# A change to a kernel

A Trainium2 kernel in Tile. Each change is traced through the code before it is run; then its result is given, and at the end why.

## The inputs

From the reference program:

~~~python
D_MODEL = 1024
BATCH = 1
SEQ = 512
DEPTH = 2
HEAD_DIM = 64
SB_HEADS = 8
SB_WIDTH = SB_HEADS * HEAD_DIM
NSA_HEADS = 8
NSA_KV_HEADS = 2
NSA_GROUP = NSA_HEADS // NSA_KV_HEADS
NSA_WIDTH = NSA_HEADS * HEAD_DIM
NSA_KV_WIDTH = NSA_KV_HEADS * HEAD_DIM
NSA_BRANCHES = 3
CMP_LEN = 32
CMP_STRIDE = 16
CMP_HIDDEN = 256
SEL_BLOCK = 64
SEL_TOP_N = 8
WINDOW = 512
Q_BLOCK = 128
ROPE_THETA = 10000.0
NORM_EPS = 1e-6
FORCED_BONUS = 1e4
NEG_INF = -1e30
IN_SPLITS = (SB_WIDTH, SB_WIDTH, SB_WIDTH, SB_WIDTH,
             NSA_WIDTH,
             NSA_KV_WIDTH, NSA_KV_WIDTH,
             NSA_KV_WIDTH, NSA_KV_WIDTH,
             NSA_KV_WIDTH, NSA_KV_WIDTH,
             NSA_BRANCHES * NSA_HEADS,
             NSA_WIDTH,
             D_MODEL, D_MODEL)
N_IN = 4 * SB_WIDTH + NSA_WIDTH + 6 * NSA_KV_WIDTH + NSA_BRANCHES * NSA_HEADS + NSA_WIDTH + 2 * D_MODEL
kernel_name = 'hybrid_stickbreak_nsa_block'
_drawn_inputs = setup_inputs
def setup_inputs(seed: int = 0) -> dict:
    key = jax.random.key(seed)
    ks = jax.random.split(key, 14)
    f32 = jnp.float32
    x = jax.random.normal(ks[0], (BATCH, SEQ, D_MODEL), f32)
    offsets = jax.random.randint(ks[1], (BATCH, 1), 0, SEQ, dtype=jnp.int32)
    positions = (jnp.arange(SEQ, dtype=jnp.int32)[None, :] + offsets).astype(jnp.int32)
    norm_g = 1.0 + 0.02 * jax.random.normal(ks[2], (DEPTH, D_MODEL), f32)
    w_in = jax.random.normal(ks[3], (DEPTH, D_MODEL, N_IN), f32) * D_MODEL ** -0.5
    q_norm_g = 1.0 + 0.02 * jax.random.normal(ks[4], (DEPTH, HEAD_DIM), f32)
    k_norm_g = 1.0 + 0.02 * jax.random.normal(ks[5], (DEPTH, NSA_BRANCHES, HEAD_DIM), f32)
    cmp_pe = 0.1 * jax.random.normal(ks[6], (DEPTH, 2, CMP_LEN, HEAD_DIM), f32)
    cmp_w1 = jax.random.normal(ks[7], (DEPTH, 2, CMP_LEN * HEAD_DIM, CMP_HIDDEN), f32) * (CMP_LEN * HEAD_DIM) ** -0.5
    cmp_b1 = 0.01 * jax.random.normal(ks[8], (DEPTH, 2, CMP_HIDDEN), f32)
    cmp_w2 = jax.random.normal(ks[9], (DEPTH, 2, CMP_HIDDEN, HEAD_DIM), f32) * CMP_HIDDEN ** -0.5
    w_up_a = jax.random.normal(ks[10], (DEPTH, SB_WIDTH, D_MODEL), f32) * SB_WIDTH ** -0.5
    w_up_b = jax.random.normal(ks[11], (DEPTH, NSA_WIDTH, D_MODEL), f32) * NSA_WIDTH ** -0.5
    w_out = jax.random.normal(ks[12], (DEPTH, D_MODEL, D_MODEL), f32) * D_MODEL ** -0.5
    return {'x': x, 'positions': positions, 'norm_g': norm_g, 'w_in': w_in,
            'q_norm_g': q_norm_g, 'k_norm_g': k_norm_g, 'cmp_pe': cmp_pe,
            'cmp_w1': cmp_w1, 'cmp_b1': cmp_b1, 'cmp_w2': cmp_w2,
            'w_up_a': w_up_a, 'w_up_b': w_up_b, 'w_out': w_out}
def setup_inputs(seed=0):
    import zlib
    import numpy as np
    out = dict(_drawn_inputs(seed))
    spreads = {}
    factors = {'norm_g': 5.504, 'q_norm_g': 8.0, 'k_norm_g': 8.0, 'cmp_pe': 4.383, 'cmp_b1': 8.0}
    for name, (base, spread) in spreads.items():
        noise = np.random.default_rng([zlib.crc32(name.encode()), seed]).standard_normal(out[name].shape)
        drawn = base * np.exp(spread * noise) if base else spread * noise
        out[name] = __import__('jax').numpy.asarray(drawn.astype(out[name].dtype))
    for name, factor in factors.items():
        out[name] = (out[name] * factor).astype(out[name].dtype)
    return out
~~~

## The kernel

This version passes the check below. Parts that the changes do not touch are left out, as marked.

~~~python
import heapq
import math
from collections import deque
from contextlib import ExitStack
import numpy as np
import concourse.bass as bass
import concourse.tile as tile
from concourse import mybir
from concourse._compat import with_exitstack
from concourse.masks import make_identity
F32 = mybir.dt.float32
F32R = mybir.dt.float32r
BF16 = mybir.dt.bfloat16
I32 = mybir.dt.int32
AF = mybir.ActivationFunctionType
ALU = mybir.AluOpType
AX = mybir.AxisListType
PSUM = bass.MemoryType.PSUM
P = 128
S = 512
D = 1024
KD = D // P
NT = S // P
DEPTH = 2
NIN = 5912
HD = 64
C_SQ, C_SK, C_SV, C_SZ, C_NQ = 0, 512, 1024, 1536, 2048
C_KC, C_VC, C_KS, C_VS, C_KW, C_VW = 2560, 2688, 2816, 2944, 3072, 3200
C_NG, C_NZ, C_GA, C_GB = 3328, 3352, 3864, 4888
NCMP = 31
EPS = 1e-6
NEG = -1e30
VN = 280
PRIO = 300
FIRST_R = 6
N_WARM = (3, 2, 2, 3)
LAT = {'norm': 5.0, 'mlp_t': 6.5, 'mlp_w2': 3.5, 'mlp_k': 16.0, 'sb0': 3.0, 'sb': 4.5, 'ang': 1.5, 'sin': 0.5}
PRIO_SB = 600
PRIO_EV = 900
X_GAP = (3.5, 3.4)
Y_GAP = 1.5
Y_LAT = (8.5, 8.0, 8.0, 10.0)
N_GATE = 13
@with_exitstack
def kernel_body(
    ctx: ExitStack,
    tc: tile.TileContext,
    x: bass.AP,
    positions: bass.AP,
# ... lines 50 to 63 left out
):
    nc = tc.nc
    V, A, T, G = nc.vector, nc.scalar, nc.tensor, nc.gpsimd
    ctx.enter_context(tc.manual_schedule(engines={mybir.EngineType.PE}))
    cp = ctx.enter_context(tc.tile_pool(name="cp", bufs=1))
    hp = ctx.enter_context(tc.tile_pool(name="hp", bufs=KD))
    wraw = ctx.enter_context(tc.tile_pool(name="wraw", bufs=4))
    wsp = ctx.enter_context(tc.tile_pool(name="wsp", bufs=3))
    zp = ctx.enter_context(tc.tile_pool(name="zp", bufs=1))
    gp = ctx.enter_context(tc.tile_pool(name="gp", bufs=1))
    wk = ctx.enter_context(tc.tile_pool(name="wk", bufs=6))
    ps = ctx.enter_context(tc.tile_pool(name="ps", bufs=1, space=PSUM))
    dram = ctx.enter_context(tc.tile_pool(name="dr", bufs=1, space=bass.MemoryType.DRAM))
    def bank(tag, bufs):
        return ps.tile([P, 512], F32, tag=tag, name=tag, bufs=bufs)
    def acc_bank():
        return bank("acc", 2)
    def s_bank():
        return bank("S", 4)
    def o_bank():
        return bank("o", 1)
    def t_bank():
        return bank("tp", 1)
    gin = cp.tile([16, P], F32, name="gin")
    nc.scalar.dma_start(gin, norm_g.rearrange("l (k p) -> (l k) p", p=P))
    cst = cp.tile([P, 34], F32, name="cst")
    nc.scalar.dma_start(cst, consts_in)
    mpos_i = cp.tile([HD, 32], I32, name="mpos_i")
# ... lines 92 to 95 left out
    identf = cp.tile([P, P], F32, name="identf")
    make_identity(nc, identf)
    identb = cp.tile([P, P], BF16, name="identb")
    V.tensor_copy(identb, identf)
    onesf = cp.tile([P, P], F32, name="onesf")
    V.memset(onesf, 1.0)
    eps_t = cp.tile([P, 1], F32, name="eps_t")
    V.memset(eps_t, EPS)
    halfpi = cp.tile([P, 1], F32, name="halfpi")
    V.memset(halfpi, math.pi / 2)
    xs = [dram.tile([KD, P, S], F32, name=f"xs{l}") for l in range(depth)]
    r_bc = cp.tile([P, S], F32, name="r_bc")
    r_col = cp.tile([P, NT], F32, name="r_col")
    cols = cp.tile([P, 32], F32, name="cols")
    with tc.high_priority(offset=3000):
        pt = t_bank()
# ... lines 112 to 115 left out
    def order(ins, before):
        tc.add_manual_dep(ins.ins, before.ins.name,
                          mybir.DependencyInfo(mybir.DependencyClass.NoSync, mybir.DependencyReason.DATA),
                          reason="table order")
    def load_table(name, after=()):
        ld = tc.keep_in_program_order(A.preload_act_table_set(name))
        for i in after:
            order(ld, i)
        return ld
    def load_exp_ln(after=()):
        return load_table("natural_log_exp_and_others", after)
    lns, exps, sigs = deque(maxlen=10), deque(maxlen=10), deque(maxlen=2)
    def act_ln(dst, src, **kw):
        lns.append(act_exp(dst, src, AF.Ln, **kw))
    def sigmoid_exp_ln(dst, src):
        A.activation(dst, src, AF.Abs)
        A.activation(dst, dst, AF.Exp, scale=-1.0)
        act_ln(dst, dst, bias=1.0)
        V.scalar_tensor_tensor(dst, src, 0.0, dst, op0=ALU.min, op1=ALU.subtract)
        A.activation(dst, dst, AF.Exp)
    def copy_pool(dst, src):
        G.tensor_scalar(dst, src, 1.0, 0.0, op0=ALU.mult, op1=ALU.add)
    blk = cp.tile([P, P], F32, name="blk")
# ... lines 139 to 141 left out
    nones = cp.tile([P, P], F32R, name="nones")
    V.tensor_scalar(nones, onesf, -1.0, None, op0=ALU.mult)
    scr = wk.tile([P, P], F32, tag="wk", name="scr")
    G.affine_select(scr, onesf, pattern=[[-1, P]], compare_op=ALU.is_ge, fill=0.0, base=0, channel_multiplier=1)
    ntri = cp.tile([P, P], F32R, name="ntri")
    V.tensor_scalar(ntri, scr, -1.0, None, op0=ALU.mult)
    zero = wk.tile([P, P], F32, tag="wk", name="zero")
    V.memset(zero, 0.0)
    mk_sb = cp.tile([P, P], F32, name="mk_sb")
    V.memset(mk_sb, -NEG)
    G.affine_select(mk_sb, mk_sb, pattern=[[1, P]], compare_op=ALU.is_gt, fill=NEG, base=0, channel_multiplier=-1)
    mk_n = cp.tile([P, 2, P], BF16, name="mk_n")
    mtmp2 = wk.tile([P, P], F32, tag="wk", name="mtmp2")
# ... lines 155 to 157 left out
    mk_c = cp.tile([P, NT, 32], F32, name="mk_c")
# ... lines 159 to 163 left out
    valid = cp.tile([P, NT], F32, name="valid")
# ... lines 165 to 170 left out
    MAGIC = 12582912.0
    def reduce_angle(ang, kt):
        V.tensor_scalar(kt, ang, 1.0 / (2 * math.pi), MAGIC, op0=ALU.mult, op1=ALU.add)
        V.tensor_scalar(kt, kt, MAGIC, None, op0=ALU.subtract)
        for c in (C1, C2, C3):
            V.scalar_tensor_tensor(ang, kt, -c, ang, op0=ALU.mult, op1=ALU.add)
        V.tensor_scalar(ang, ang, -3.1415925, 3.1415925, op0=ALU.max, op1=ALU.min)
    cos_t = cp.tile([P, S], F32, name="cos_t")
    sin_t = cp.tile([P, S], F32, name="sin_t")
    cos_m = cp.tile([HD, 32], F32, name="cos_m")
    sin_m = cp.tile([HD, 32], F32, name="sin_m")
    pe_t = cp.tile([P, DEPTH, 2, 32], F32, name="pe_t")
    vcz = cp.tile([P, 2, P], F32, name="vcz")
# ... lines 184 to 187 left out
    def act_exp(dst, src, func, **kw):
        ins = A.activation(dst, src, func, **kw)
        if sin_tab.n > 0:
            sin_tab.n -= 1
            order(ins, sin_tab.load)
        return ins
    def angles_load():
        pos_i = wk.tile([P, S], I32, tag="wk", name="pos_i")
        nc.sync.dma_start(pos_i, positions[0:1, :].to_broadcast([P, S]))
        pc.later(LAT["ang"], lambda: angles_reduce(pos_i))
    def angles_reduce(pos_i):
        V.tensor_copy(sin_t, pos_i)
        V.tensor_scalar(sin_t, sin_t, cst[:, 0:1], None, op0=ALU.mult)
        reduce_angle(sin_t, cos_t)
        V.tensor_copy(sin_m, mpos_i)
        mp1 = cp.tile([HD, 1], F32, name="mp1")
        V.tensor_reduce(mp1, sin_m, axis=AX.X, op=ALU.add)
        V.tensor_scalar(mp1, mp1, 1.0 / 32, None, op0=ALU.mult)
        V.tensor_scalar(sin_m, cst[:HD, 2:34], mp1, None, op0=ALU.mult)
        reduce_angle(sin_m, cos_m)
        pc.later(LAT["sin"], angles_sin)
    def angles_sin():
        A.activation(cos_t, sin_t, AF.Abs)
        A.activation(cos_m, sin_m, AF.Abs)
        sins = [A.activation(cos_t, cos_t, AF.Sin, bias=halfpi, scale=-1.0),
                A.activation(sin_t, sin_t, AF.Sin, scale=cst[:, 1:2]),
                A.activation(cos_m, cos_m, AF.Sin, bias=halfpi[:HD], scale=-1.0),
                A.activation(sin_m, sin_m, AF.Sin)]
        for i in sins:
            for j in lns:
                order(i, j)
        sin_tab.load, sin_tab.n = load_exp_ln(sins), 8
    def finish_r(hs):
        pr = t_bank()
        T.matmul(pr, onesf, hs.ssq, start=True, stop=True)
        y0 = wk.tile([P, S], F32, tag="wk", name="ry0")
        yy = wk.tile([P, S], F32, tag="wk", name="ryy")
# ... lines 225 to 227 left out
        vv = wk.tile([P, S], F32, tag="wk", name="rvv")
# ... lines 229 to 232 left out
    def finish_r_col():
        pt = t_bank()
        for i in range(NT):
            T.transpose(pt[:, i * 2:i * 2 + 1], r_bc[0:1, i * P:(i + 1) * P], identf[0:1, 0:1])
        V.tensor_copy(r_col, pt[:, 0:2 * NT].rearrange("p (i t) -> p i t", t=2)[:, :, 0])
    def split_x(hs, l, k, xk):
        hh = hp.tile([P, S], F32R, tag="hh", name="hh")
        hl = hp.tile([P, S], F32R, tag="hl", name="hl")
        gc = cols[:, l * KD + k:l * KD + k + 1]
        A.activation(hh, xk, AF.Copy, scale=gc)
        V.scalar_tensor_tensor(hl, xk, gc, hh.bitcast(F32), op0=ALU.mult, op1=ALU.subtract)
        hs.hh.append(hh)
        hs.hl.append(hl)
    def x_block(hs, l, k, xk):
        G.dma_start(xs[l][k], xk)
        sq = wk.tile([P, S], F32, tag="wk", name="xsq")
        if k == 0:
            A.activation(hs.ssq, xk, AF.Square)
        else:
            A.activation(sq, xk, AF.Square)
            V.tensor_add(hs.ssq, hs.ssq, sq)
        split_x(hs, l, k, xk)
    def new_h():
        hs = H()
        hs.hh, hs.hl = [], []
        hs.ssq = cp.tile([P, S], F32, tag="ssq", name="ssq")
        return hs
    class Pacer:
        def __init__(self):
            self.now = 0.0
            self.seq = 0
            self.due = []
            self.fill = deque()
        def tick(self, us):
            self.now += us
        def later(self, us, fn):
            self.seq += 1
            heapq.heappush(self.due, (self.now + us, self.seq, fn))
        def run_due(self, force=False):
            while self.due and (force or self.due[0][0] <= self.now):
                heapq.heappop(self.due)[2]()
                force = False
        def step(self):
            self.run_due()
            if self.fill:
                if next(self.fill[0], "end") == "end":
                    self.fill.popleft()
                return True
            if self.due:
                self.run_due(force=True)
                return True
            return False
        def pump(self, us):
            end = self.now + us
            while self.now < end and self.fill:
                self.step()
        def until(self, cond):
            while not cond():
                assert self.step()
        def drain(self):
            while self.step():
                pass
    pc = Pacer()
    def mm(out, lhsT, rhs, start, stop, us, **kw):
        T.matmul(out, lhsT, rhs, start=start, stop=stop, **kw)
        pc.tick(us)
    def tr(out, in_, ident):
        T.transpose(out, in_, ident)
        pc.tick(0.11)
    W = H()
    W.plan, W.raw, W.split, W.i, W.ahead, W.first = [], {}, {}, 0, 3, 3
    def w_load(i):
        key = W.plan[i]
        kind, l = key[0], key[1]
        raw = wraw.tile([P, 1120], F32, tag="raw", name="raw")
# ... lines 308 to 341 left out
    def w_split(i):
# ... lines 343 to 347 left out
        hi = wsp.tile([P, 1120], F32R, tag="hi", name="whi")[:, :n].rearrange("p (k c) -> p k c", k=rv.shape[1])
        lo = wsp.tile([P, 1120], F32R, tag="lo", name="wlo")[:, :n].rearrange("p (k c) -> p k c", k=rv.shape[1])
# ... lines 350 to 354 left out
    def w_ahead(i):
        for j in range(i, min(i + 4, len(W.plan))):
            if j not in W.raw:
                w_load(j)
        for j in range(i, min(i + W.ahead, len(W.plan))):
            if j not in W.split:
                w_split(j)
    def w_get(*key):
        i = W.i
        assert W.plan[i] == key, (W.plan[i], key)
        W.i += 1
        w_ahead(i)
        return W.split[i]
    def gemm_k(po, wh, wl, ah, al):
        n = len(ah)
        for k in range(n):
            mm(po, wh[:, k], ah[k], k == 0, False, 0.216)
            mm(po, wl[:, k], ah[k], False, False, 0.216)
            mm(po, wh[:, k], al[k], False, k == n - 1, 0.216)
    def gemm(po, wh, wl, ah, al):
        n = len(ah)
        for k in range(n):
            mm(po, wh[:, k], ah[k], k == 0, False, 0.216)
            yield
            mm(po, wh[:, k], al[k], False, False, 0.216)
            yield
        for k in range(n):
            mm(po, wl[:, k], ah[k], False, k == n - 1, 0.216)
            yield
    def proj(l, kind, c):
        wh, wl = w_get(kind, l, c)
        po = acc_bank()
        yield from gemm(po, wh, wl, hs.hh, hs.hl)
        return po
    def proj_tok(l, pieces, evac):
# ... lines 390 to 392 left out
        for i in range(NT):
            po = acc_bank()
            sl = slice(i * P, (i + 1) * P)
            for k in range(KD):
                wh, wl = (h0, h1)[k // 4]
                hh, hl = hs.hh[k][:, sl], hs.hl[k][:, sl]
                mm(po[:, :n], hh, wh[:, k % 4], k == 0, False, 0.113)
                mm(po[:, :n], hh, wl[:, k % 4], False, False, 0.113)
                mm(po[:, :n], hl, wh[:, k % 4], False, k == KD - 1, 0.113)
                yield
            evac(i, po)
    def wkt(name):
        return wk.tile([P, S], F32, tag="wk", name=name)
    def norm_rope(po, gcol, copy, done):
        xq = wkt("xq")
        sq = wkt("sq")
        with tc.high_priority(offset=PRIO_EV):
            V.tensor_mul(xq, po, r_bc)
            A.activation(sq, xq, AF.Square)
        def rest():
            pm = t_bank()
            mm(pm, blk, sq, True, True, 0.86)
            y0 = wkt("y0")
            vv = sq
            with tc.high_priority(offset=PRIO):
                act_ln(y0, pm, bias=eps_t)
# ... lines 419 to 432 left out
            V.tensor_add(rot, xq, rot)
            done(rot)
        pc.later(LAT["norm"], rest)
    def stack_q(X, q):
        for g in range(2):
            a, b = slice(g * HD, (g + 1) * HD), slice((1 - g) * HD, (2 - g) * HD)
            A.activation(X[a, g], q[a], AF.Copy)
            V.tensor_sub(X[b, g], q[a], X[a, g].bitcast(F32))
    VS_P = [((C_SV + c * 256, 256),) for c in range(2)]
    VN_P = ((C_VS, 128), (C_VW, 152))
    def sb_plan(l, j):
        return [("col", l, C_SQ + j * P), ("col", l, C_SK + j * P)]
    def tok_plan(l, p):
        return [("tok", l, p, 0), ("tok", l, p, 1)]
    X_FILL = [('q', 0), ('sq', 1), ('sk', 1), ('sq', 2), ('sk', 2), ('cmp', 0), ('q', 1), ('mlp', 0), ('vs', 1), ('mlp', 1), ('sq', 3), ('sk', 3), ('k', 0), ('mlp', 2), ('q', 2), ('mlp', 3), ('k', 1), ('q', 3), ('vn', 0)]
    Y_FILL = [("z", 0), ("g", 0), ("g", 1), ("g", 2), ("g", 3), ("z", 1), ("g", 4), ("g", 5), ("z", 2),
              ("g", 6), ("g", 7), ("z", 3)] + [("g", a) for a in range(8, N_GATE)]
    G_TAGS = [("gv", 4), ("sph0", 2), ("spl0", 2), ("e", 2), ("w", 2), ("sK2", 2), ("gx", 2)]
    def gate_col(a):
        return (C_GA, C_GB)[a % 2] + a // 2 * P
    def g_tile(tag, dt=F32, n=S):
        return gp.tile([P, n], dt, tag=tag, name=tag, bufs=dict(G_TAGS)[tag])
    def fill_plan(l, kind, a):
        if kind == "vs":
            return tok_plan(l, VS_P[a])
        if kind == "vn":
            return tok_plan(l, VN_P)
        if kind == "mlp":
            return [("w1", l, 0, a), ("w1", l, 1, a)]
        if kind == "cmp":
            return [("col", l, C_KC), ("col", l, C_VC)]
        if kind == "z":
            return [("col", l, C_SZ + a * P), ("pair", l, C_NZ + a * HD)]
        if kind == "q":
            return [("pair", l, C_NQ + a * HD)]
        return [("col", l, {"sq": C_SQ + a * P, "sk": C_SK + a * P, "k": (C_KS, C_KW)[a % 2],
                            "g": gate_col(a)}[kind])]
    for l in range(depth):
        W.plan += sb_plan(l, 0) + tok_plan(l, VS_P[0])
        for kind, a in X_FILL:
            W.plan += fill_plan(l, kind, a)
        for kind, a in Y_FILL:
# ... lines 475 to 479 left out
    x_sb = [zp.tile([P, D], F32, tag=f"y{i}", name=f"x_sb{i}") for i in range(NT)]
# ... lines 481 to 484 left out
    ssc = cp.tile([P, 4, 2 * NT], F32, name="ssc")
    keep = tc.keep_in_program_order
    def first_sq(i):
        with tc.high_priority(offset=3000):
            xv = x_sb[i].rearrange("p (h s) -> p h s", h=2)
            keep(A.activation(g_tile("gx"), xv[:, 0], AF.Square, accum_out=ssc[:, 0, 2 * i:2 * i + 1]))
            keep(V.scalar_tensor_tensor(g_tile("gx"), xv[:, 1], 1.0, xv[:, 1], op0=ALU.mult, op1=ALU.mult,
                                        accum_out=ssc[:, 0, 2 * i + 1:2 * i + 2]))
    def first_tr(ks):
        pos = [s_bank() for _ in ks]
        for i in range(NT):
            if len(ks) > 1:
                for _ in range(N_WARM[i]):
                    T.matmul(warm[:, :P], onesf, onesf, start=True, stop=True)
            for po, k in zip(pos, ks):
                tr(po[:, i * P:(i + 1) * P], x_sb[i][:, k * P:(k + 1) * P], identf)
        return pos
    first_xk = []
    def first_x(k, po):
        xk = g_tile(("e", "w", "sph0", "spl0")[k % 4])
        hh = hp.tile([P, S], F32R, tag="hh", name="hh")
        hl = hp.tile([P, S], F32R, tag="hl", name="hl")
        gc = cols[:, k:k + 1]
        with tc.high_priority(offset=3000):
            keep(A.copy(xk, po))
            G.tensor_scalar(hh, xk, gc, 0.0, op0=ALU.mult, op1=ALU.add)
            keep(V.scalar_tensor_tensor(hl, xk, gc, hh.bitcast(F32), op0=ALU.mult, op1=ALU.subtract))
        first_xk.append(xk)
        hs.hh.append(hh)
        hs.hl.append(hl)
    def first_r():
# ... lines 516 to 526 left out
        for i in range(NT):
            dg = wk.tile([P, P], F32, tag="wk", name="dg")
# ... lines 529 to 531 left out
    def first_r_bc(dgs):
        po = t_bank()
        for i in range(NT):
            mm(po[:, i * P:(i + 1) * P], onesf, dgs[i], True, True, 0.214)
        A.copy(r_bc, po)
    def first_pe():
        smin = wk.tile([8, 2, HD], F32, tag="wk", name="smin")
        pein = wk.tile([P, 2, HD], F32, tag="wk", name="pein")
# ... lines 540 to 543 left out
        def first_pe_t():
            pt = t_bank()
            T.transpose(pt[:, 0:P], pein.rearrange("p a d -> p (a d)"), identf)
            T.transpose(pt[:, P:P + 8], smin.rearrange("p a d -> p (a d)"), identf[0:8, 0:8])
            V.tensor_copy(pe_t.rearrange("p l a c -> p (l a c)"), pt[:, 0:P])
            V.tensor_scalar(cols[:, 16:18], pt[:, P:P + 2], -1.0 / 16, None, op0=ALU.mult)
            V.tensor_scalar(cols[:, 18:24], pt[:, P + 2:P + 8], -0.5, None, op0=ALU.mult)
        pc.later(8.0, first_pe_t)
    for l in range(depth):
        yt = [None] * 4
        last = l == depth - 1
        with ExitStack() as lc:
            at = lc.enter_context(tc.tile_pool(name=f"at{l}", bufs=1, reuse_waits="tile"))
            sb_in, n_in, n_q = {}, {}, {}
            done = set()
            kN1 = [at.tile([P, NT, 2, P], F32R, name=f"kN1{g}") for g in range(2)]
            kN2 = at.tile([P, NT, 2, P], F32R, name="kN2")
            vN = at.tile([P, NT, VN], F32, name="vN")
            w2t = at.tile([P, 2, 2, HD], F32, name="w2t")
            gkc = at.tile([HD, HD], F32, name="gkc")
            kC = at.tile([P, 2, 2, 32], F32R, name="kC")
            f_t = [zp.tile([P, 8, P], F32, tag=f"y{2 + hf}", name=f"f_t{hf}") for hf in range(2)]
            f_v = [f.rearrange("p k (a g c) -> p k a g c", a=2, g=2) for f in f_t]
            def prep_vs(c):
                def evac_s(i, po):
                    with tc.high_priority(offset=PRIO_EV):
                        V.tensor_scalar(vS[i][:, c * 256:(c + 1) * 256], po[:, :256], r_col[:, i:i + 1], None,
                                        op0=ALU.mult)
                yield from proj_tok(l, VS_P[c], evac_s)
                done.add(("vs", c))
            def prep_vn():
                def evac_n(i, po):
                    with tc.high_priority(offset=PRIO_EV):
                        A.activation(vN[:, i], po[:, :VN], AF.Copy, scale=r_col[:, i:i + 1])
                yield from proj_tok(l, VN_P, evac_n)
                vg = wk.tile([P, NT, VN - 256], F32, tag="wk", name="vg")
                V.tensor_copy(vg, vN[:, :, 256:])
                sigmoid_exp_ln(vN[:, :, 256:], vg)
                done.add("vn")
            def prep_cmp():
                for f in f_v:
# ... lines 585 to 601 left out
            def prep_k(b):
                po = yield from proj(l, "col", (C_KS, C_KW)[b])
                def fin(kk):
                    kv = kk.rearrange("p (i k) -> p i k", i=NT)
                    for g in range(2):
                        gs = slice(g * HD, (g + 1) * HD)
                        A.activation(kN1[g][gs, :, b], kv[gs], AF.Copy)
                        V.tensor_copy(kN1[g][(1 - g) * HD:(2 - g) * HD, :, b], kv[gs])
                        V.tensor_sub(kN2[gs, :, b], kv[gs], kN1[g][gs, :, b].bitcast(F32))
                    done.add(("k", b))
                norm_rope(po, cols[:, 18 + 3 * l + 1 + b:18 + 3 * l + 2 + b], A.copy, fin)
            mlp = H()
            def prep_mlp(q):
                wm = [w_get("w1", l, a, q) for a in range(2)]
                if q == 0:
                    mlp.u = at.tile([P, 256], F32, name="mlp_u")
                    b1t = wk.tile([P, 256], F32, tag="wk", name="b1t")
                    for a in range(2):
                        nc.sync.dma_start(b1t[a * HD:(a + 1) * HD], cmp_b1[l, a:a + 1].to_broadcast([HD, 256]))
                        nc.sync.dma_start(w2t[:, a], cmp_w2[l, a].rearrange("(t p) d -> p t d", p=P))
                    nc.sync.dma_start(gkc, k_norm_g[l, 0:1].to_broadcast([HD, HD]))
                    mlp.acc = b1t
                po = acc_bank()
                for k in range(4):
                    kc = q * 4 + k
                    for a in range(2):
                        mm(po[a * HD:(a + 1) * HD, :256], f_t[kc // 8][:, kc % 8, a * HD:(a + 1) * HD],
                           wm[a][:, k], k == 0, k == 3, 0.44)
                        yield
                with tc.high_priority(offset=PRIO_EV):
                    V.tensor_add(mlp.u, po[:, :256], mlp.acc)
                mlp.acc = mlp.u
                if q == 3:
                    mlp_act()
            def mlp_act():
                with tc.high_priority(offset=PRIO_SB):
                    u1 = mlp.u
                    s1 = g_tile("e", n=256)
                    sigmoid_exp_ln(s1, u1)
                    V.tensor_mul(u1, u1, s1)
                    pc.later(LAT["mlp_t"], lambda: mlp_t(u1))
            def mlp_t(u1):
                with tc.high_priority(offset=PRIO_SB):
                    pt = t_bank()
                    for t in range(2):
                        tr(pt[:, t * P:(t + 1) * P], u1[:, t * P:(t + 1) * P], identf)
                    ht = g_tile("w", n=256).rearrange("p (t c) -> p t c", t=2)
                    V.tensor_copy(ht.rearrange("p t c -> p (t c)"), pt[:, :256])
                    hv2 = g_tile("w", n=256).rearrange("p (t a c) -> p t a c", t=2, a=2)
                    for t in range(2):
                        V.tensor_copy(hv2[:, t], ht[:, t:t + 1, HD:P].to_broadcast([P, 2, HD]))
                    pc.later(LAT["mlp_w2"], lambda: mlp_w2(ht, hv2))
            def mlp_w2(ht, hv2):
                with tc.high_priority(offset=PRIO_SB):
                    pt = t_bank()
                    for t in range(2):
                        mm(pt[0:HD, 0:HD], ht[:, t, 0:HD], w2t[:, 0, t], t == 0, t == 1, 0.2, skip_group_check=True)
                    for t in range(2):
                        mm(pt[:, HD:P], hv2[:, t].rearrange("p a c -> p (a c)"), w2t[:, 1, t], False, t == 1, 0.2,
                           skip_group_check=True)
                    kc_t = at.tile([HD, HD], F32, name="kc_t")
                    V.tensor_copy(kc_t, pt[0:HD, 0:HD])
                    for i2 in range(2):
                        for g in range(2):
                            rs = slice(i2 * HD + g * 32, i2 * HD + g * 32 + 32)
                            V.tensor_copy(vcz[rs, i2, g * HD:(g + 1) * HD], pt[rs, HD:P])
                    ksq = at.tile([HD, HD], F32, name="ksq")
                    ksv = at.tile([HD, 4], F32, name="ksv")
                    A.activation(ksq, kc_t, AF.Square, accum_out=ksv[:, 0:1])
                    V.tensor_scalar(ksv[:, 0:1], ksv[:, 0:1], 1.0 / HD, EPS, op0=ALU.mult, op1=ALU.add)
                    A.activation(ksv[:, 1:2], ksv[:, 0:1], AF.Ln)
# ... lines 673 to 678 left out
                    kr = at.tile([HD, 2, HD], F32, name="kr")
# ... lines 680 to 685 left out
                    V.tensor_copy(kr[:, 1], kr[:, 0])
                    pc.later(LAT["mlp_k"], lambda: mlp_k(kr))
            def mlp_k(kr):
                with tc.high_priority(offset=PRIO_SB):
                    pt = t_bank()
                    tr(pt[:, 0:HD], kr.rearrange("p a d -> p (a d)"), identf[0:HD, 0:HD])
                    ptv = pt[:, 0:HD].rearrange("p (g c) -> p g c", g=2)
                    A.activation(kC[:, :, 0], ptv, AF.Copy)
                    for g in range(2):
                        a, b = slice(g * HD, (g + 1) * HD), slice((1 - g) * HD, (2 - g) * HD)
                        V.tensor_sub(kC[a, g, 1], ptv[a, g], kC[a, g, 0].bitcast(F32))
                        V.memset(kC[b, g, 1].bitcast(F32), 0.0)
                    done.add("cmp")
            def sb_tiles(j):
                R = H()
                R.sX = px.tile([P, 2, S], F32R, tag="sX", name="sX", bufs=2)
                R.sK1 = px.tile([P, 2, S], F32R, tag="sK1", name="sK1", bufs=2)
                R.sK2 = g_tile("sK2", F32R)
                return R
            def sb_evac_q(R, po):
                q = wkt("q")
                with tc.high_priority(offset=PRIO_EV):
                    V.scalar_tensor_tensor(q, po, 0.125, r_bc, op0=ALU.mult, op1=ALU.mult)
                    stack_q(R.sX, q)
            def sb_evac_k(R, po):
                kk = wkt("kk")
                with tc.high_priority(offset=PRIO_EV):
                    V.tensor_mul(kk, po, r_bc)
                    for g in range(2):
                        gs = slice(g * HD, (g + 1) * HD)
                        A.activation(R.sK1[gs, g], kk[gs], AF.Copy)
                        V.tensor_copy(R.sK1[(1 - g) * HD:(2 - g) * HD, g], kk[gs])
                        V.tensor_sub(R.sK2[gs], kk[gs], R.sK1[gs, g].bitcast(F32))
            def proj_sbq(j):
                sb_in[j] = sb_tiles(j)
                po = yield from proj(l, "col", C_SQ + j * P)
                sb_evac_q(sb_in[j], po)
            def proj_sbk(j):
                po = yield from proj(l, "col", C_SK + j * P)
                sb_evac_k(sb_in[j], po)
                pc.later(LAT["sb"], lambda: done.add(("sb", j)))
            def set_nX(j, q):
                nX = at.tile([P, 2, S], F32R, tag="nX", name="nX", bufs=2)
                stack_q(nX, q)
                n_in[j] = nX
            def proj_nq(j):
                po = yield from proj(l, "pair", C_NQ + j * HD)
                def fin(q):
                    if j < 2:
                        set_nX(j, q)
                    else:
                        n_q[j] = g_tile("gx")
                        V.tensor_copy(n_q[j], q)
                    done.add(("q", j))
                norm_rope(po, cols[:, 16 + l:17 + l], A.copy, fin)
            def proj_z(j):
                zt = py.tile([P, 2, S], F32, tag="P", name="zt", bufs=5)
# ... lines 743 to 746 left out
                sg = py.tile([P, 2, S], F32, tag="P", name="sg", bufs=5)
# ... lines 748 to 750 left out
                if j == 0:
                    order(th, tanh_table)
                if ("o", j) in done:
                    V.scalar_tensor_tensor(zt, sg, 1.0, zt, op0=ALU.add, op1=ALU.mult)
                    V.scalar_tensor_tensor(yt[j], yt[j], 0.5, zt, op0=ALU.mult, op1=ALU.mult)
                else:
                    V.scalar_tensor_tensor(yt[j][:, 1], sg[:, 1], 1.0, zt[:, 1], op0=ALU.add, op1=ALU.mult)
                    V.scalar_tensor_tensor(zt[:, 0], sg[:, 0], 1.0, zt[:, 0], op0=ALU.add, op1=ALU.mult)
                    V.scalar_tensor_tensor(yt[j][:, 0], yt[j][:, 0], 0.5, zt[:, 0], op0=ALU.mult, op1=ALU.mult)
                done.add(("z", j))
            gates = {}
            g_tags = [t for t, b in G_TAGS for _ in range(b)]
            def proj_g(a):
                po = yield from proj(l, "col", gate_col(a))
                g = g_tile(g_tags[a])
                with tc.high_priority(offset=PRIO_EV):
                    V.tensor_mul(g, po, r_bc)
                gates[a] = g
            def sb_qk(t):
                j, kb = t // NT, NT - 1 - t % NT
                R = sb_in[j]
# ... lines 772 to 774 left out
                for h, z in enumerate(zb):
                    mm(z[:, :n], R.sK1[:, h, ks], R.sX[:, h, kb * P:], True, False, n * .00043)
                for h, z in enumerate(zb):
                    gs = slice(h * HD, (h + 1) * HD)
                    mm(z[:, :n], R.sK2[gs, ks], R.sX[gs, h, kb * P:], False, True, n * .00043)
                with tc.high_priority(offset=PRIO_SB):
                    for h in range(2):
# ... lines 782 to 788 left out
                        sp = [g_tile(f"sp{t}0", F32R) if kb == 0 else px.tile([P, n], F32R, tag=f"sp{t}{kb}", name="sp", bufs=2)
# ... lines 790 to 794 left out
            def sb_cs(t):
                j, kb = t // NT, NT - 1 - t % NT
                R = sb_in[j]
                n = S - kb * P
                R.w[kb] = []
                for h in range(2):
                    z = R.z[kb][h]
                    for kk in (kb + 1, kb) if kb < NT - 1 else (kb,):
                        off = (kk - kb) * P
                        for u in range(2):
                            mm(z[:, off:n], ntri if kk == kb else nones, R.sp[h, kk][u], False,
                               kk == kb and u == 1, 0.04 + (n - off) * .00034, skip_group_check=True)
                    w = g_tile("w")
                    with tc.high_priority(offset=PRIO_SB):
                        act_exp(w[:, :n], z[:, :n], AF.Exp)
                    R.w[kb].append(w)
                if 0 < kb < NT - 1:
                    for h in range(2):
                        sb_sum(R, h, kb, n - P)
            def sb_sum(R, h, kb, n):
                (h0, l0), (h1, l1) = R.sp[h, kb], R.sp[h, kb + 1]
                h0, l0 = h0[:, P:], l0[:, P:]
                tt = wk.tile([P, 2, 256], F32, tag="wk", name="sum")
                t1, t2 = tt[:, 0, :n], tt[:, 1, :n]
                with tc.high_priority(offset=PRIO_SB):
                    G.tensor_add(t1, h0.bitcast(F32), h1.bitcast(F32))
                    G.tensor_add(t2, l0.bitcast(F32), l1.bitcast(F32))
                    G.tensor_add(t1, t1, t2)
                    copy_pool(h0, t1)
                    G.tensor_sub(l0, t1, h0.bitcast(F32))
            def sb_pv(t):
                j, kb = t // NT, NT - 1 - t % NT
                R = sb_in[j]
# ... lines 828 to 834 left out
                if kb == 0:
                    yt[j] = zp.tile([P, 2, S], F32, tag=f"y{j}", name="y")
                    A.activation(yt[j][:, 0], R.o, AF.Copy)
            def cmp_qk(j):
# ... lines 839 to 846 left out
                sc = py.tile([P, NT, 2, 32], F32, tag="sc", name="sc", bufs=1)
                st = py.tile([P, 3, NT, 2], F32, tag="st", name="st", bufs=2)
# ... lines 849 to 861 left out
            def cmp_t(sc):
                pt = t_bank()
                scf = sc.rearrange("p i g c -> p (i g c)")
                for t in range(2):
                    tr(pt[:, t * P:(t + 1) * P], scf[:, t * P:(t + 1) * P], identf)
                pcT = py.tile([P, 2, P], F32, tag="pcT", name="pcT", bufs=1)
                A.activation(pcT.rearrange("p t q -> p (t q)"), pt[:, :256], AF.Copy)
                return pcT
            def cmp_pv(pcT):
                o = o_bank()
                for i in range(NT):
                    mm(o[:, i * P:(i + 1) * P], vcz[:, i % 2], pcT[:, i // 2], i == 0, False, 0.22,
                       skip_group_check=True)
                return o
            def n_halves(i):
                return [(0, min(2, i + 1))] + ([(2, i + 1)] if i > 1 else [])
            def nsa_qk(j, i):
                nX = n_in[j]
                qs = slice(i * P, (i + 1) * P)
                nk = i + 1
                halves = n_halves(i)
                nh = len(halves)
                pr = [py.tile([P, NT, 2, P], F32, tag="P", name="pr", bufs=5) for _ in range(2)]
                mx = py.tile([P, 2, 2, 2], F32, tag="mx", name="mx", bufs=3)
                dn = py.tile([P, 2, 2, 2], F32, tag="dn", name="dn", bufs=3)
                rc = py.tile([P, 2, 2], F32, tag="rc", name="rc", bufs=3)
                sb = [[s_bank() for _ in halves] for _ in range(2)]
                for hf, (a, b) in enumerate(halves):
                    w = (b - a) * 256
                    for g in range(2):
                        mm(sb[g][hf][:, :w], nX[:, g, qs], kN1[g][:, a:b].rearrange("p k t c -> p (k t c)"),
                           True, False, w * .00043)
                    for g in range(2):
                        gs = slice(g * HD, (g + 1) * HD)
                        mm(sb[g][hf][:, :w], nX[gs, g, qs], kN2[gs, a:b].rearrange("p k t c -> p (k t c)"),
                           False, b < nk, w * .00043)
                for g in range(2):
                    mm(sb[g][-1][:, w - 256:w], identb, mk_n.rearrange("p t c -> p (t c)"), False, True, 0.11)
                for g in range(2):
                    sbk = []
                    for hf, (a, b) in enumerate(halves):
                        sbk.append(sb[g][hf][:, :(b - a) * 256].rearrange("p (k t c) -> p t k c", t=2, c=P))
                        V.tensor_reduce(mx[:, hf, g], sbk[-1], axis=AX.XY, op=ALU.max, negate=True)
                    if nh == 2:
                        V.tensor_tensor(mx[:, 0, g], mx[:, 0, g], mx[:, 1, g], op=ALU.min)
                    for hf, (a, b) in enumerate(halves):
                        for t in range(2):
                            exps.append(A.activation(pr[g][:, a:b, t], sbk[hf][:, t], AF.Exp,
                                                     bias=mx[:, 0, g, t:t + 1], accum_out=dn[:, hf, g, t:t + 1]))
                    if nh == 2:
                        V.tensor_add(dn[:, 0, g], dn[:, 0, g], dn[:, 1, g])
                    V.reciprocal(rc[:, g], dn[:, 0, g])
                    V.tensor_mul(rc[:, g], rc[:, g],
                                 vN[:, i, 264:280].rearrange("p (t g r) -> p t g r", t=2, g=2)[:, :, g, j])
                    for t in range(2):
                        V.tensor_scalar(pr[g][:, :nk, t], pr[g][:, :nk, t], rc[:, g, t:t + 1], None, op0=ALU.mult)
                return pr
            def nsa_pv(o, pr, i, gap):
# ... lines 920 to 922 left out
                def pv(kb, pT):
                    for t in range(2):
                        for g in range(2):
                            mm(o[g * HD:(g + 1) * HD, qs], vN[:, kb, t * P + g * HD:t * P + (g + 1) * HD],
                               pT[:, g, t], False, kb == nk - 1 and t == 1, 0.115, skip_group_check=True)
                for kb in range(nk):
                    pt = t_bank()
# ... lines 930 to 933 left out
                    pT = py.tile([P, 2, 2, P], F32, tag="pT", name="pT", bufs=3)
# ... lines 935 to 943 left out
                pv(*pend)
            fills = {"sq": proj_sbq, "sk": proj_sbk, "vs": prep_vs, "cmp": lambda a: prep_cmp(), "k": prep_k,
                     "mlp": prep_mlp, "vn": lambda a: prep_vn(), "q": proj_nq, "g": proj_g, "z": proj_z}
            eng.copy = copy_pool if l > 0 else A.copy
            with ExitStack() as lx:
                px = lx.enter_context(tc.tile_pool(name=f"px{l}", bufs=1, reuse_waits="tile"))
                vS = [g_tile("gv") for _ in range(NT)]
                R = sb_in[0] = sb_tiles(0)
# ... lines 952 to 961 left out
                def first_mm(k, u, part=(0, 1)):
                    wh, wl = pq[u]
                    if 0 in part:
                        mm(po[u], wh[:, k], hs.hh[k], k == 0, False, 0.216)
                        mm(po[u], wl[:, k], hs.hh[k], False, False, 0.216)
                    if 1 in part:
                        mm(po[u], wh[:, k], hs.hl[k], False, k == KD - 1, 0.216)
                if l == 0:
                    for k, b in enumerate(pos4):
# ... lines 971 to 1007 left out
                sb_evac_k(R, po[1])
                pc.later(LAT["sb0"], lambda: done.add(("sb", 0)))
                pc.fill.append(prep_vs(0))
                pc.fill.extend([fills[kind](a) for kind, a in X_FILL])
                NS = 4 * NT
                for t in range(NS + 2):
                    if t >= 2:
                        pc.until(lambda: ("vs", (t - 2) // (2 * NT)) in done)
                        sb_pv(t - 2)
                    if t < NS:
                        j = t // NT
                        pc.until(lambda: ("sb", j) in done)
                        R = sb_in[j]
                        if t % NT == 0:
                            R.sp, R.z, R.w = {}, {}, {}
                        sb_qk(t)
                    pc.pump(X_GAP[0])
                    if 1 <= t <= NS:
                        sb_cs(t - 1)
                    pc.pump(X_GAP[1])
                pc.until(lambda: "cmp" in done and "vn" in done and ("k", 1) in done and ("q", 3) in done)
            with ExitStack() as ly:
                py = ly.enter_context(tc.tile_pool(name=f"py{l}", bufs=1, reuse_waits="tile"))
                pc.fill.extend([fills[kind](a) for kind, a in Y_FILL])
                sc = cmp_qk(0)
                pr = {0: nsa_qk(0, 0)}
                ready = pc.now + Y_LAT[0]
                for u in range(16):
                    j, i = u // NT, u % NT
                    pc.pump(ready - pc.now)
                    if u == 0:
                        pcT = cmp_t(sc)
                    if u < 15:
                        j2 = (u + 1) // NT
                        pc.until(lambda: j2 in n_in)
                        pr[u + 1] = nsa_qk(j2, (u + 1) % NT)
                        ready = pc.now + Y_LAT[(u + 1) % NT]
                        if i == 2 and j < 2:
                            set_nX(j + 2, n_q[j + 2])
                    if i == 0:
                        o = cmp_pv(pcT)
                    nsa_pv(o, pr.pop(u), i, Y_GAP)
                    if i == 2 and j < 3:
                        pc.until(lambda: j + 1 in n_in)
                        sc = cmp_qk(j + 1)
                    if i == 3:
                        if ("z", j) in done:
                            V.scalar_tensor_tensor(yt[j][:, 1], o, 0.5, yt[j][:, 1], op0=ALU.mult, op1=ALU.mult)
                        else:
                            A.activation(yt[j][:, 1], o, AF.Copy)
                        done.add(("o", j))
                        if j < 3:
                            pcT = cmp_t(sc)
                pc.drain()
        eng.copy = A.copy
        with ExitStack() as lc:
            up = lc.enter_context(tc.tile_pool(name=f"up{l}", bufs=1, reuse_waits="tile"))
            yh, yl = [], []
            for b in range(2):
                for j in range(4):
                    th = up.tile([P, S], F32R, name=f"yh{b}{j}")
                    tl = up.tile([P, S], F32R, name=f"yl{b}{j}")
# ... lines 1070 to 1073 left out
            def run(g):
                try:
                    while True:
                        next(g)
                except StopIteration as e:
                    return e.value
# ... lines 1080 to 1083 left out
            for m in range(KD):
# ... lines 1085 to 1095 left out
                if m < 4:
                    t2 = zp.tile([P, 2, S], F32R, tag=f"y{m}", name="m")
                    th, tl = t2[:, 0], t2[:, 1]
                else:
                    th = up.tile([P, S], F32R, name=f"mh{m}")
                    tl = up.tile([P, S], F32R, name=f"ml{m}")
# ... lines 1102 to 1119 left out
                    def store(n=n, xk=xk):
                        pt = s_bank()
                        for i in range(NT):
                            tr(pt[:, i * P:(i + 1) * P], xk[:, i * P:(i + 1) * P], identf)
                        xo2 = g_tile("w").rearrange("p (i c) -> p i c", i=NT)
                        A.activation(xo2.rearrange("p i c -> p (i c)"), pt, AF.Copy)
                        nc.sync.dma_start(out[0].rearrange("(i p) c -> p i c", p=P)[:, :, n * P:(n + 1) * P], xo2)
# ... lines 1127 to 1133 left out
_INS = ['x', 'positions', 'norm_g', 'w_in', 'q_norm_g', 'k_norm_g', 'cmp_pe', 'cmp_w1', 'cmp_b1', 'cmp_w2',
        'w_up_a', 'w_up_b', 'w_out']
_OUTS = [((1, S, D), 'float32')]
def shape_constants():
    inv = (10000.0 ** (-np.arange(32) / 32.0)).astype(np.float32)
    c = np.zeros((P, 34), np.float32)
    c[:, 0] = inv[np.arange(P) % 32]
    c[:, 1] = np.where(np.arange(P) % HD < 32, -1.0, 1.0)
    c[:, 2:] = inv
    return c
def kernel(**inputs):
    import concourse.bacc as _bacc
    from concourse.bass_utils import run_bass_kernel_spmd as _run
    nc = _bacc.Bacc("TRN2", target_bir_lowering=False, num_devices=1)
    arrays, args = {}, []
    given = [(n, np.ascontiguousarray(inputs[n])) for n in _INS] + [("consts", shape_constants())]
    for name, a in given:
        arrays[f"in_{name}_dram"] = a
        args.append(nc.dram_tensor(f"in_{name}_dram", a.shape, mybir.dt.from_np(a.dtype), kind="ExternalInput").ap())
    for i, (shape, dtype) in enumerate(_OUTS):
        dt = mybir.dt.from_np(np.dtype(dtype))
        args.append(nc.dram_tensor(f"out_{i}_dram", shape, dt, kind="ExternalOutput").ap())
# ... lines 1156 to 1160 left out
~~~

## The check

Each version is built for the chip and then run in the instruction-level simulator with its race detector on. The run must end, and the outputs must be finite and agree with the reference within bounds. A version can fail by a data race, a semaphore race, a deadlock, NaN or inf, wrong values, a read of memory that it has not written, or a refusal by the build. The simulator fills memory that was never written with NaN and refuses most reads of bytes that still belong to an earlier tile. Tile gives a tile its slot at its first write; tiles of one tag take their slots in the order in which the code first writes them, while other ready work may be reordered; a deadlock over slots is found when the kernel is built.

## Change 1, to the kernel above

~~~diff
--- before.py
+++ after.py
@@ -34,7 +34,7 @@
 PRIO = 300
 FIRST_R = 6
 N_WARM = (3, 2, 2, 3)
-LAT = {'norm': 5.0, 'mlp_t': 6.5, 'mlp_w2': 3.5, 'mlp_k': 16.0, 'sb0': 3.0, 'sb': 4.5, 'ang': 1.5, 'sin': 0.5}
+LAT = {'norm': 5.0, 'mlp_t': 11.0, 'mlp_w2': 5.0, 'mlp_k': 20.0, 'sb0': 3.0, 'sb': 4.5, 'ang': 1.5, 'sin': 0.5}
 PRIO_SB = 600
 PRIO_EV = 900
 X_GAP = (3.5, 3.4)
@@ -444,7 +444,8 @@
         return [("col", l, C_SQ + j * P), ("col", l, C_SK + j * P)]
     def tok_plan(l, p):
         return [("tok", l, p, 0), ("tok", l, p, 1)]
-    X_FILL = [('q', 0), ('sq', 1), ('sk', 1), ('sq', 2), ('sk', 2), ('cmp', 0), ('q', 1), ('mlp', 0), ('vs', 1), ('mlp', 1), ('sq', 3), ('sk', 3), ('k', 0), ('mlp', 2), ('q', 2), ('mlp', 3), ('k', 1), ('q', 3), ('vn', 0)]
+    X_FILL = [('q', 0), ('sq', 1), ('sk', 1), ('cmp', 0), ('sq', 2), ('sk', 2), ('vs', 1), ('mlp', 0), ('mlp', 1), ('sq', 3),
+              ('sk', 3), ('mlp', 2), ('q', 1), ('mlp', 3), ('k', 0), ('k', 1), ('vn', 0), ('q', 2), ('q', 3)]
     Y_FILL = [("z", 0), ("g", 0), ("g", 1), ("g", 2), ("g", 3), ("z", 1), ("g", 4), ("g", 5), ("z", 2),
               ("g", 6), ("g", 7), ("z", 3)] + [("g", a) for a in range(8, N_GATE)]
     G_TAGS = [("gv", 4), ("sph0", 2), ("spl0", 2), ("e", 2), ("w", 2), ("sK2", 2), ("gx", 2)]
@@ -657,7 +658,7 @@
                     for t in range(2):
                         mm(pt[0:HD, 0:HD], ht[:, t, 0:HD], w2t[:, 0, t], t == 0, t == 1, 0.2, skip_group_check=True)
                     for t in range(2):
-                        mm(pt[:, HD:P], hv2[:, t].rearrange("p a c -> p (a c)"), w2t[:, 1, t], False, t == 1, 0.2,
+                        mm(pt[:, HD:P], hv2[:, t].rearrange("p a c -> p (a c)"), w2t[:, 1, t], t == 0, t == 1, 0.2,
                            skip_group_check=True)
                     kc_t = at.tile([HD, HD], F32, name="kc_t")
                     V.tensor_copy(kc_t, pt[0:HD, 0:HD])
@@ -1025,7 +1026,7 @@
                     if 1 <= t <= NS:
                         sb_cs(t - 1)
                     pc.pump(X_GAP[1])
-                pc.until(lambda: "cmp" in done and "vn" in done and ("k", 1) in done and ("q", 3) in done)
+                pc.until(lambda: "cmp" in done and "vn" in done and ("k", 1) in done and ("q", 1) in done)
             with ExitStack() as ly:
                 py = ly.enter_context(tc.tile_pool(name=f"py{l}", bufs=1, reuse_waits="tile"))
                 pc.fill.extend([fills[kind](a) for kind, a in Y_FILL])
@@ -1043,6 +1044,7 @@
                         pr[u + 1] = nsa_qk(j2, (u + 1) % NT)
                         ready = pc.now + Y_LAT[(u + 1) % NT]
                         if i == 2 and j < 2:
+                            pc.until(lambda: ("q", j + 2) in done)
                             set_nX(j + 2, n_q[j + 2])
                     if i == 0:
                         o = cmp_pv(pcT)
~~~

### Trace

1. Hunks in order.
- `LAT`: `mlp_t`, `mlp_w2`, `mlp_k` fire later; moves tiles of tags "tp", "w" in trace order.
- `X_FILL` reordered; `W.plan` is built from the same list; `('q', 2), ('q', 3)` now last; touches "gx", "nX", "wk", "acc".
- `mlp_w2`: the second group gets `start = t == 0` on bank "tp", `pt[:, HD:P]`.
- The X-phase exit waits for `("q", 1)` instead of `("q", 3)`.
- Y loop: new `pc.until` on `("q", j + 2)` before `set_nX`.

2. `X_FILL` content: q 0-3, sq/sk 1-3, cmp, vs 1, mlp 0-3, k 0-1, vn: 19 entries, as before. Fills run one at a time from `self.fill[0]`, so `w_get` meets `W.plan` in order. cmp precedes mlp 0, so `f_t` is written before its read. mlp 0 to 3 stay ordered for `mlp.acc`. sq j precedes sk j, so `sb_in[j]` exists. q1 precedes the exit condition, so `n_in[1]` is set.

3. PSUM flags in `mlp_w2`. Does the new start spoil `pt[0:HD, 0:HD]`? The Trainium skill, "PSUM — Partial Sum Buffer", says a first matmul clears written-bits, not data, over the bank on the quadrants it writes, and that matmuls complete in program order. Group 1 (t=0 start, t=1 add) is finished before group 2 starts. Group 2 at t=0 clears the bits on all four quadrants and overwrites columns 64..127; t=1 adds. Columns 0..63 keep their data for `V.tensor_copy(kc_t, pt[0:HD, 0:HD])`, and no further matmul writes them. Both results are correct; partitions 64..127 no longer depend on older bits.

4. Slots of "sX", "sK1", "sK2" (2 each). `proj_sbq(j)` writes sX of head j at `sb_evac_q`, and `proj_sbk(j)` writes sK at `sb_evac_k`; head j takes the slot of head j-2, last read by `sb_qk(4(j-2)+3)`. Could a write be traced before that read? Costs: a `proj` is 24 x 0.216 = 5.18; `proj_tok` is 32 x 0.339 = 10.85; cmp about 10.4; mlp 8 x 0.44 = 3.5. Each t takes about 6.9 of pump plus its own matmuls.
- sq2 ends after vs0, q0, sq1, sk1, cmp, sq2 = 42 of fill time. Before the change it came at 31.6, so it is now later.
- sq3 ends at 42 + 5.18 + 10.85 + 7.0 + 5.18 = 70.2; before: 31.6 + 5.18 + 10.4 + 5.18 + 3.5 + 10.85 + 3.5 + 5.18 = 75.4. It is clearly safe with `sb_qk(7)` traced. Fill used before t=7: about 3 (`sb0`), 10.85 at most forced by vs0, otherwise 7 x 6.9 = 48, so roughly 55. 70 is well past this, and the slot is free in PE order.

5. Tag "w" (2 slots). `mlp_t` takes `ht` and `hv2`, both slots, until `mlp_w2` fires 5.0 later. `sb_cs` writes two "w" tiles that `sb_pv` of the next t releases. Two cycles are possible:
- `mlp_t` between `sb_cs(t-1)` and `sb_pv(t-1)`: `ht` waits for a later PE `sb_pv`, while "tp" (1 bank) stays held by `pt`. This locks if another `t_bank` PE write or `mlp_w2` lands before that `sb_pv`.
- `sb_cs` between `mlp_t` and `mlp_w2`: its `w` waits for `mlp_w2`; this locks if `sb_pv` is traced before `mlp_w2`.
Timing: mlp3 ends at fill 70.2 + 5.18 + 3.5 + 5.18 + 3.5 = 87.6. Stalls on `("sb", 2)` and `("sb", 3)` are small: sk3 at 75.4 + 4.5 = 80 against t=12 at about 3 + 83. So mlp3 ends near t=12, `mlp_t` near t=13 to 14, inside the sb loop. The period holds 3.5, 3.4 and about 2 of sb matmuls. With a delay of 5.0, `mlp_t` in the second pump (3.4 long) puts `mlp_w2` after the next `sb_pv`; safe unless `rest` of k0 falls between. `mlp_t` in the first pump is safe only if `mlp_w2` is due before the second pump ends: at least 3.4 plus the `sb_cs` ticks remain, so a late firing is marginal. `sb_qk` and `sb_pv` are partly left out, so the exact phase cannot be fixed.

6. Tag "gx" (2 slots): `n_q[2]`, `n_q[3]`. `g_tags` puts gx at indices 14, 15, beyond `N_GATE = 13`. No contention.

7. Moved wait. Remaining fill after mlp3 is 5.18 x 4 + 10.85 = 31.6; "cmp" needs 11 + 5 + 20 = 36, so q2 and q3 are mostly traced in X. Their tiles use `wk`, `gp`, `at`, which outlive `px`. Any late `fin` is covered by `pc.until(lambda: ("q", j + 2) in done)` before `n_q[j + 2]` is read. `set_nX(2)` follows `nsa_qk(0, 3)` as before.

8. Weighing. The PSUM change, plan order and moved wait close on printed lines. The riskiest new access is `set_nX(j + 2, n_q[j + 2])`, closed by the new `pc.until`. The open risk is a build-time slot deadlock on "w" and "tp" from step 5, possible for some phases but not shown. A pass is forecast, with deadlock second.

Verdict before the run: it passes the check (chance of passing: 62 in 100).

### Result

The version passed the check. It also gave the right result on a Trainium2 chip.

## Why change 1 passed

A near version read memory that it had not written, or went out of bounds:

~~~text
RuntimeError: Attempt to read data for psum tensor tp_1952 (id: 75) accessed memory that's potentially conflicting with
  - tp_1882 (line 78, id: 73)
~~~

From that version to this one:

~~~diff
--- before.py
+++ after.py
@@ -659,5 +659,5 @@
                         mm(pt[0:HD, 0:HD], ht[:, t, 0:HD], w2t[:, 0, t], t == 0, t == 1, 0.2, skip_group_check=True)
                     for t in range(2):
-                        mm(pt[:, HD:P], hv2[:, t].rearrange("p a c -> p (a c)"), w2t[:, 1, t], False, t == 1, 0.2,
+                        mm(pt[:, HD:P], hv2[:, t].rearrange("p a c -> p (a c)"), w2t[:, 1, t], t == 0, t == 1, 0.2,
                            skip_group_check=True)
                     kc_t = at.tile([HD, HD], F32, name="kc_t")
~~~

The deciding line is `t == 0` as start on the second group of `mlp_w2`. The Trainium skill, "PSUM — Partial Sum Buffer", states the rule: a first matmul clears written-bits only on the quadrants it writes, and a matmul without that flag adds wherever a bit is set.

The first group writes `pt[0:HD, 0:HD]`, so it clears partitions 0..63 only. With `False`, the write to `pt[:, HD:P]` on partitions 64..127 depends on the bits left by the previous tile of "tp", which has one bank. Where they are set, it adds onto that tile's bytes. This fits the message: a read for `tp_1952` conflicting with `tp_1882`. The instruction is not named; `tp_1882` is likely `pm` of `rest`, where `mm(pm, blk, sq, True, True, 0.86)` sets all 512 columns on 128 partitions, moved between `mlp_t` and `mlp_w2` by the new fill order and the longer `LAT` delays together.

The earlier kernel also had `False`. It was likely protected because `mlp_t` used the bank last: its second transpose, on columns 128..255, would leave columns 64..127 clear if it carries the flag, which is not printed.

With `t == 0` the bits of all four quadrants are cleared and columns 64..127 are overwritten, while the finished data in columns 0..63 that `kc_t` copies stays. On a chip the near version would likely corrupt `vcz` rows 64..127 (not run).

The trace in hindsight. The forecast was right. Step 3 decided it: "partitions 64..127 no longer depend on older bits". It tested only whether the new start does harm and missed that the other hunks, the new fill order and delays, make it necessary. Step 8 therefore ranked `set_nX(j + 2, n_q[j + 2])` as riskiest, while the near version failed on "tp". The sums 31.6, 42, 70.2, 75.4, 87.6 and 36 recount correctly. Steps 4 and 5 rested on left-out lines: the 10.4 for `prep_cmp`, and the phase of `sb_qk` and `sb_pv`. The build settles step 5's doubt: this version has no slot deadlock on "w" and "tp".

To carry over. When a change reorders the users of a shared PSUM bank, check each group that opens without a start flag: unless an earlier start in the same tile covers every quadrant it writes and the groups use disjoint columns, or a VectorE memset first sets the region to 0.0, it adds onto whatever the bank's previous tile left with bits set.
